# A change to a kernel

A Trainium2 kernel in raw Bass. Each change is traced through the code before it is run; then its result is given, and at the end why.

## The inputs

From the reference program:

~~~python
D_MODEL = 1024
BATCH = 1
SEQ = 256
DEPTH = 2
CHUNK = 64
EPS = 1e-6
ROPE_BASE = 10000.0
RET_HEADS = 4
RET_DIM = 128
RET_VDIM = 128
ATT_HEADS = 8
ATT_DIM = 64
ATT_LEFT_CHUNKS = 8
REL_CLIP = 128
REL_SIZE = CHUNK - 1 + REL_CLIP + 1
SB_HEADS = 16
SB_DIM = 64
SB_BLOCK = 128
N_EXPERTS = 16
N_GROUPS = 4
TOP_K = 2
D_EXPERT = 512
N_EVEN = (DEPTH + 1) // 2
N_ODD = DEPTH // 2
RET_W = RET_HEADS * RET_DIM
RET_VW = RET_HEADS * RET_VDIM
ATT_W = ATT_HEADS * ATT_DIM
EVEN_IN = 2 * RET_W + 2 * RET_VW + 3 * ATT_W
EVEN_MIX = RET_VW + ATT_W
EVEN_SPLITS = (RET_W, 2 * RET_W, 2 * RET_W + RET_VW, 2 * RET_W + 2 * RET_VW,
               2 * RET_W + 2 * RET_VW + ATT_W, 2 * RET_W + 2 * RET_VW + 2 * ATT_W)
SB_W = SB_HEADS * SB_DIM
ODD_IN = 3 * SB_W
HEAD_DIM = 64
N_A_LAYERS = DEPTH // 2
N_B_LAYERS = DEPTH - N_A_LAYERS
MEM_LEN = 256
MEM_HEADS = 4
MEM_W = MEM_HEADS * HEAD_DIM
RWKV_HEADS = (D_MODEL - MEM_W) // HEAD_DIM
RWKV_W = RWKV_HEADS * HEAD_DIM
BLOCK = 128
def setup_inputs(seed=0):
    out = dict(first_inputs(seed))
    for name, value in second_inputs(seed + 1).items():
        if name != "x":
            out[name + "_2"] = value
    return out
def setup_inputs(seed=0):
    import zlib
    import numpy as np
    out = dict(_drawn_inputs(seed))
    spreads = {}
    factors = {'att_q_norm_g': 8.0,
     'att_k_norm_g': 3.64,
     'ffn_pre_norm_2': 4.765,
     'mix_norm_2': 3.517,
     'ffn_post_norm_2': 5.769,
     'mem_norm_2': 8.0,
     'mem_q_norm_2': 8.0,
     'mem_k_norm_2': 8.0,
     'a_w_up_2': 5.368,
     'a_a0_2': 3.176,
     'a_kk_scale_2': 64.0,
     'a_k_a_2': 6.016,
     'a_lnx_g_2': 52.633,
     'a_lnx_b_2': 64.0,
     'b_q_norm_2': 8.0,
     'kv_norm_2': 22.355,
     'kv_k_norm_2': 21.697,
     'rel_bias_2': 17.36}
    for name, (base, spread) in spreads.items():
        noise = np.random.default_rng([zlib.crc32(name.encode()), seed]).standard_normal(out[name].shape)
        drawn = base * np.exp(spread * noise) if base else spread * noise
        out[name] = __import__('jax').numpy.asarray(drawn.astype(out[name].dtype))
    for name, factor in factors.items():
        out[name] = (out[name] * factor).astype(out[name].dtype)
    return out
~~~

## The kernel

This version passes the check below. Parts that the changes do not touch are left out, as marked.

~~~python
from contextlib import ExitStack
import math
import numpy as np
import concourse.bass as bass
from concourse import mybir
F32 = mybir.dt.float32
F32R = mybir.dt.float32r
BF16 = mybir.dt.bfloat16
U32 = mybir.dt.uint32
I32 = mybir.dt.int32
ALU = mybir.AluOpType
ACT = mybir.ActivationFunctionType
AX = mybir.AxisListType
P = 128
T = 256
NT = T // P
D = 1024
KD = D // P
# ... lines 19 to 21 left out
RAW, EXTRA = 3, 3
PIECE = 2048
# ... lines 24 to 31 stand in the diff
NE = 16
DFF = 2816
HC = 256
WIDE = 2 * 512 // HC * 2
SPARSE = 12
MOE_STEPS = WIDE + SPARSE
# ... lines 38 to 43 left out
ADA_W = 6 * D
ADA_PART = ADA_W // 4
ADA_PIECES = KD * ADA_W // PIECE
# ... lines 47 to 50 left out
def constants():
# ... lines 52 to 58 left out
    keep = np.concatenate([
# ... lines 60 to 111 left out
    def add(self, kind, what, free, slot=None, first=None):
# ... lines 113 to 182 left out
    for row in range(KD):
# ... lines 184 to 201 left out
PL = plan()
STAGES = {**PL.gemms, **PL.swi}
NORMS = ["n_mem", "n_even", "n_moe0", "n_odd", "n_moe1", "n_pre0", "n_mix0", "n_post0", "n_kv", "n_mix1", "n_post1"]
SHIFTED = ["n_even", "n_moe0", "n_odd", "n_moe1"]
WHOLE = ["n_even", "n_moe0", "n_moe1"]
SPLITS = {"n_even": 4, "even_mix": 4, "n_moe0": 4, "n_odd": 8, "odd_mix": 8, "n_moe1": 4, "n_pre0": 8, "n_mix0": 8, "a_mix": 4,
          "n_post0": 8, "n_kv": 8, "n_pre1": 8, "n_mix1": 8, "b_mix": 2, "n_post1": 8}
SPLIT_BASE = {nm: sum(list(SPLITS.values())[:i]) for i, nm in enumerate(SPLITS)}
SPLIT_OF = {"even_in": "n_even", "even_out": "even_mix", "odd_in": "n_odd", "odd_out": "odd_mix",
            "a_in": "n_mix0", "a_out": "a_mix", "kv": "n_kv", "b_q": "n_mix1", "b_out": "b_mix"}
HT, XN, PROJ, ROWS, WORK = 0, 2048, 4096, 11264, 15360
POOL = 24576
X_STEPS = {"even_out": "resid", "moe0": "halves", "odd_out": "resid", "moe1": "halves", "pre0": "tokens",
           "a_out": "resid", "post0": "tokens", "pre1": "tokens", "b_out": "resid", "post1": "tokens"}
X_PIECES = {"resid": 2, "halves": 3, "tokens": 3}
X_BASE = {nm: sum(X_PIECES[k] for k in list(X_STEPS.values())[:i]) for i, nm in enumerate(X_STEPS)}
X_NEW = {nm: i + 1 for i, nm in enumerate(X_STEPS)}
# ... lines 219 to 221 left out
def squares(nm):
    if nm not in STREAMED:
        return [(t, 0, D, 0, None) for t in range(NT)]
    src = NORM_OF[nm]
    kind, at, new = X_STEPS[src], X_BASE[src], ("x_new", X_NEW[src])
# ... lines 227 to 241 left out
def build(nc, a, out):
    ctx = ExitStack()
    with ctx:
        def sb(name, shape, dt=F32):
            return ctx.enter_context(nc.sbuf_tensor(name, shape, dt))
        sems = {}
        def sem(name):
            if name not in sems:
                sems[name] = ctx.enter_context(nc.semaphore(name))
            return sems[name]
        scratch_bias = nc.dram_tensor("bias_rows", [20, 512], F32, kind="Internal").ap()
# ... lines 253 to 256 left out
        h_hi = sb("h_hi", [P, KD, T], F32R)
        h_lo = sb("h_lo", [P, KD, T], F32R)
# ... lines 259 to 262 left out
        keep = sb("keep", [P, a["c_keep"].shape[1]])
        gcols = sb("gcols", [P, 17, KD])
        rcols = sb("rcols", [P, 50])
        omu = sb("omu", [P, SHIFT_TILES])
# ... lines 267 to 270 left out
        gains64 = sb("gains64", [P, 8, 64])
# ... lines 272 to 274 left out
        psum = ctx.enter_context(nc.psum_tensor("psum", [P, 8, 512], F32))
        def bank(b, n=1):
            return psum[:, b, :] if n == 1 else psum[:, b:b + n, :].rearrange("p b n -> p (b n)")
        def view(off, *dims):
            n = int(np.prod(dims))
            v = pool[:, off:off + n]
            if len(dims) == 2:
                return v.rearrange("p (a b) -> p a b", a=dims[0])
            if len(dims) == 3:
                return v.rearrange("p (a b c) -> p a b c", a=dims[0], b=dims[1])
            return v
        off = 0
        K = {}
        for nm, w in (("centred", 128), ("ident", 128), ("ones", 128), ("neg_from", 128), ("neg_ones", 128), ("head_cols", 2), ("lower", 16), ("head_slide", 22)):
            K[nm] = keep[:, off:off + w]
            off += w
        ident = K["ident"]
        hT = view(HT, KD, T)
# ... lines 293 to 316 left out
        mem_h = [view(PROJ + 4096, KD, T), view(WORK + 5376, KD, T)]
# ... lines 318 to 324 left out
        NGAIN = {"n_even": mgain[:, 0, :], "n_moe0": mgain[:, 1, :], "n_odd": mgain[:, 2, :],
                 "n_moe1": mgain[:, 3, :], "n_pre0": gcols[:, 4, :], "n_pre1": gcols[:, 5, :],
                 "n_mix0": gcols[:, 6, :], "n_mix1": gcols[:, 7, :], "n_post0": gcols[:, 8, :],
                 "n_post1": gcols[:, 9, :],
                 "n_kv": gcols[:, 12, :]}
        NSHIFT = {"n_even": mcols[:, 0, 0, :], "n_moe0": mcols[:, 0, 2, :], "n_odd": mcols[:, 1, 0, :],
                  "n_moe1": mcols[:, 1, 2, :]}
        NORM_BANKS = {nm: (0, 1, 2, 3) for nm in NORMS}
        for g_, nm in SPLIT_OF.items():
            if nm in NORMS and nm not in ("n_even", "n_kv") and PL.gemms[g_]["base"] % 4 < 2:
                NORM_BANKS[nm] = (4, 5, 6, 7)
        for nm in ("n_moe0", "n_moe1", "n_post0"):
            NORM_BANKS[nm] = (0, 2, 3, 6)
        FIRST_TILE = {src_: nm for nm, src_ in NORM_OF.items() if nm in ("n_moe0", "n_moe1", "n_post0", "n_post1", "n_mix0", "n_mix1")}
        norm_diag = hT[:, KD - 1, :].rearrange("p (t n) -> p t n", t=NT)
        def norm_ps(nm, k):
            return bank(NORM_BANKS[nm][k % 4])[:, T * (k // 4):T * (k // 4) + T]
# ... lines 342 to 401 left out
        gate = view(HT, NT, 768)
# ... lines 403 to 511 left out
        block = ctx.enter_context(nc.Block())
# ... lines 513 to 584 left out
        def _(pl):
# ... lines 586 to 597 left out
              .then_inc(sem("cols_in"), 16)
            pl.dma_start(router_b[:, :], a["router_b"].partition_broadcast(P)).then_inc(sem("cols_in"), 16)
            pl.dma_start(router_w[:, :, :], a["router_w"].rearrange("(k p) n -> p k n", p=P)).then_inc(sem("cols_in"), 16)
            hot = view(WORK + 2176, 4, 512)
            pl.dma_start(hot[:, 0:2, :], a["c_hot_rel"].rearrange("(k p) n -> p k n", p=P)).then_inc(sem("hot_in"), 16)
            pl.dma_start(hot[0:32, 2, :], a["c_hot_t5"]).then_inc(sem("hot_in"), 16)
            pl.dma_start(hot[0:12, 3, :], a["c_ban"]).then_inc(sem("hot_in"), 16)
            pl.dma_start(view(WORK + 4224, 2, 8), a["rel_t"].rearrange("(k p) n -> p k n", p=P)).then_inc(sem("hot_in"), 16)
            pl.dma_start(view(WORK + 4240, 12)[0:32, :], a["rel_bias_2"]).then_inc(sem("hot_in"), 16)
            pl.wait_ge(sem("h_split_lo"), SPLIT_BASE["n_even"] + SPLITS["n_even"])
            mem_weights(1, 0)
            pl.dma_start(view(WORK, 2176), a["c_even"]).then_inc(sem("even_in"), 16)
            pl.wait_ge(sem("bias_rows"), 2)
            pl.dma_start(scratch_bias[0:8, :], view(WORK + 4256, 512)[0:8, :]).then_inc(sem("even_in"), 16)
            pl.dma_start(scratch_bias[8:20, :], view(WORK + 4768, 512)[0:12, :]).then_inc(sem("even_in"), 16)
            pl.wait_ge(sem("even_in"), 48)
# ... lines 614 to 620 stand in the diff
                src = bass.AP(tensor=scratch_bias.tensor, offset=row * 512 + 128 - P * t, ap=[[1, P], [1, n]])
                return pl.dma_start(dst, src)
            pl.wait_ge(sem("mem_ps"), 2)
            pl.wait_ge(sem("rotated"), 1)
            for h in range(8):
# ... lines 626 to 632 stand in the diff
            pl.wait_ge(sem("bias_in"), 272)
# ... lines 634 to 659 left out
            pl.wait_ge(sem("norm_T"), 8 * (NORMS.index("n_mix0") + 1))
# ... lines 661 to 696 left out
        MIX = {"even_mix": [(0, 0), (1, 1), (2, 2), (3, 3)], "a_mix": [(3, 3), (0, 4), (1, 5), (2, 0)], "b_mix": [(0, 0), (1, 1)]}
# ... lines 698 to 702 left out
        for nm, bl in TRS.items():
# ... lines 704 to 709 left out
        def _(pe):
# ... lines 711 to 743 left out
            def norm(nm):
                n = NORMS.index(nm)
# ... lines 746 to 752 stand in the diff
                        m = pe.matmul(norm_ps(nm, k)[:, P * t:P * t + P], NSRC[nm][:, t, P * k:P * k + P], norm_diag[:, t, :],
                                      start=True, stop=True)
                        if t == NT - 1:
                            m.then_inc(sem("norm_T"), 1)
# ... lines 757 to 783 left out
                                        pe.wait_ge(sem("h_split_lo"), SPLIT_BASE[split] + k + 1)
# ... lines 785 to 794 left out
                                        pe.wait_ge(sem("h_split_lo"), SPLIT_BASE[split] + part(d, t))
# ... lines 796 to 803 left out
            def swiglu(nm):
# ... lines 805 to 818 left out
                                pe.wait_ge(sem("h_split_lo"), SPLIT_BASE["n_" + nm] + k + 1)
# ... lines 820 to 841 left out
                gate_up("gate", 0)
                gate_up("up", 0)
                for c in range(1, FFN_CHUNKS):
                    gate_up("gate", c)
                    gate_up("up", c)
                    down(c - 1)
# ... lines 848 to 854 stand in the diff
                jobs, base = JOBS[kind], JOB_BASE[kind]
                probs, probs_t = probs_of(kind)
                for j in range(len(jobs) + 2):
# ... lines 858 to 891 left out
                    if 0 <= j - 1 < len(jobs):
# ... lines 893 to 902 left out
                        for s, sg in enumerate(sg for gr in groups for sg in gr):
                            for kt in range(len(sg["v"])):
                                o = T * s + P * kt
                                m = pe.transpose(turned_ps(j - 1, groups)[:, P * k:P * k + P], flat(probs[(j - 1) % 2])[:, o:o + P], ident)
                                k += 1
                        m.then_inc(sem("att_pt"), 1)
            def sums(col, n):
                third, o = col // PIECE, col % PIECE
                return acc_0[third][:, o:o + n]
            def modulation(columns):
                for j in columns:
                    for k in range(KD):
                        m = pe.matmul(bank(6 if j < 2 else 2)[:, KD * j + k:KD * j + k + 1], sums(D * (0, 1, 3, 4)[j] + P * k, P),
                                      K["ones"][:, 0:1], start=True, stop=True)
                m.then_inc(sem("mod_cols"), 1)
            def gate_row(j, b):
                for h in range(2):
                    m = pe.matmul(bank(b + h), K["ones"], sums(D * (2, 5)[j] + 512 * h, 512), start=True, stop=True)
                m.then_inc(sem("mod_rows"), 1)
            def modulation_1(n):
# ... lines 923 to 931 left out
                else:
# ... lines 933 to 936 left out
                        pe.wait_ge(sem("mod_rows_in"), 2 + n - 1)
# ... lines 938 to 949 stand in the diff
                    if n in (3, 7):
                        pe.wait_ge(sem("mem_w1"), 16 if n == 3 else 32)
                    mem_products(1, n - 3)
            def beside_even(n):
                second_memory(n)
                if n in (9, 11):
                    for e in moved("even_in", 2 if n == 9 else 3):
# ... lines 957 to 961 left out
                    pe.wait_ge(sem("tr_dve"), n // 2 - 4)
# ... lines 963 to 969 stand in the diff
                        pe.matmul(o[:, T:T + P], qk_t[:, 4 + h, P:T], qk_t[:, h, P:T], start=True, stop=True)\
                          .then_inc(sem("ret_scores"), 1)
                if n == 13:
                    for e in moved("even_in", 5):
# ... lines 974 to 986 left out
            def beside_out(n):
# ... lines 988 to 990 left out
                if n == 3:
                    pe.wait_ge(sem("ada_used"), ADA_PIECES)
# ... lines 993 to 1019 stand in the diff
            pe.wait_ge(sem("ada_used"), KD + 8)
            gate_row(0, 6)
            pe.wait_ge(sem("ret_moved"), 2)
            warm(6, 4)
            for e in moved("even_in", 6):
# ... lines 1025 to 1031 left out
                    pe.wait_ge(sem("norm_dve" if k % 2 else "norm_act"), 4 * (2 * layer + 1) + k // 2 + 1)
# ... lines 1033 to 1058 left out
            def moe(nm):
                m_ = PL.swi[nm]
                G0, U0, at, layer = m_["base"], m_["split"], m_["at"], int(nm[-1])
# ... lines 1062 to 1117 left out
                    m.then_inc(sem("gathered"), 1)
                pe.wait_ge(sem("h_split_lo"), SPLIT_BASE["n_" + nm] + 4)
# ... lines 1120 to 1259 left out
                        pe.wait_ge(sem("h_split_lo"), SPLIT_BASE["odd_mix"] + p - 1)
# ... lines 1261 to 1567 left out
        @block.scalar
        def _(act):
            done = [0]
            def step(ins):
# ... lines 1572 to 1581 stand in the diff
                act.activation(mem_vals[l], ps[:, :, 256:512], ACT.Copy)
                act.activation(mem_keys_tok[:, l], ps[:, :, 0:256], ACT.Copy).then_inc(sem("mem_moved"), 1)
            def squares_of(nm):
                n = NORMS.index(nm)
                if nm == "n_even":
                    act.wait_ge(sem("x_in"), 16)
                elif nm == "n_mem":
# ... lines 1589 to 1609 left out
            def norm(nm, between=None):
# ... lines 1611 to 1615 left out
                if nm == "n_moe0":
                    act.wait_ge(sem("mod_moved"), 2)
                if between:
# ... lines 1619 to 1633 stand in the diff
                    if nm in SHIFTED and k % 2 == 0:
                        act.activation(hT[:, k, :], norm_ps(nm, k), ACT.Identity, bias=NSHIFT[nm][:, k:k + 1],
                                       scale=NGAIN[nm][:, k:k + 1]).then_inc(sem("norm_act"), 1)
                    if nm in SHIFTED:
                        act.wait_ge(sem("norm_dve" if k % 2 else "norm_act"), 4 * SHIFTED.index(nm) + k // 2 + 1)
                        act.activation(h_hi[:, k, :], hT[:, k, :], ACT.Copy).then_inc(sem("h_split_hi"), 1)
                    else:
                        act.activation(h_hi[:, k, :], norm_ps(nm, k), ACT.Identity, bias=0.0,
                                       scale=NGAIN[nm][:, k:k + 1]).then_inc(sem("h_split_hi"), 1)
            def gemm(nm, last=None, first=None, after=None):
# ... lines 1644 to 1647 left out
                for c in range(g["n"]):
# ... lines 1649 to 1660 left out
                    ps = bank(pair_of(nm, c))
# ... lines 1662 to 1666 left out
                    if nm == "kv" and c == 2:
                        for k in range(KD):
                            if k >= 4:
                                act.wait_ge(sem("h_split_lo"), SPLIT_BASE["n_pre1"] + k - 3)
                            act.activation(h_hi[:, k, :], norm_ps("n_kv", k), ACT.Identity, bias=0.0,
                                           scale=gcols[:, 5, k:k + 1]).then_inc(sem("h_split_hi"), 1)
# ... lines 1673 to 1675 left out
                    elif kind == "feat":
                        act.activation(flat(dst[:, 0:2, :]), ps, ACT.Copy,
                                       scale=0.125 if c < 2 else 1.0).then_inc(sem("ev_act"), 1)
# ... lines 1679 to 1720 left out
            def mix_split(nm, blocks):
                for i in blocks:
                    b, at = MIX[nm][i]
                    act.wait_ge(sem("mix_ps"), MIX_BASE[nm] + i + 1)
                    act.activation(flat(h_hi[:, 2 * b:2 * b + 2, :]), bank(at), ACT.Copy).then_inc(sem("h_split_hi"), 1)
# ... lines 1726 to 1728 left out
                def split(n):
                    if n < 3 * FFN_CHUNKS:
                        split_piece(nm, n, n)
# ... lines 1732 to 1771 left out
            def modulation_1(n):
                act.wait_ge(sem("mod_rows"), n + 2)
                j, h = (n - 1) // 2, (n - 1) % 2
# ... lines 1775 to 1791 stand in the diff
                    heads(0)
                    even_turned("ret_qk", (2, 3))
                if c == 6:
                    for i in range(2):
                        act.wait_ge(sem("ret_pv"), i + 1)
                        act.activation(xn[:, :, T * i:T * i + T].rearrange("p t (h n) -> p h t n", n=P),
                                       bank(4 + i).rearrange("p (h t n) -> p h t n", h=2, t=NT), ACT.Copy).then_inc(sem("ret_moved"), 1)
# ... lines 1799 to 1807 left out
                    act.wait_ge(sem("bias_rows"), 2)
# ... lines 1809 to 1833 left out
            def moe(nm, norm_nm):
                m_ = PL.swi[nm]
                G0, U0, at, layer = m_["base"], m_["split"], m_["at"], int(nm[-1])
                def split(n):
                    if n < 6 * NE:
                        split_piece(nm, n, n)
                def gathered(k):
                    act.wait_ge(sem("gathered"), 8 * layer + k + 1)
                    gain, shift = NGAIN[norm_nm][:, k:k + 1], NSHIFT[norm_nm][:, k:k + 1]
                    act.activation(slots_a[:, k, :], bank(6)[:, 0:T], ACT.Identity, bias=shift, scale=gain)
                    act.activation(slots_b[:, k, :], bank(6)[:, T:T + P], ACT.Identity, bias=shift, scale=gain)\
                       .then_inc(sem("side_act"), 1)
# ... lines 1846 to 1863 left out
                def slots(r):
                    if r != 1:
                        act.wait_ge(sem("w_used"), U0 + at[("up", WIDE - 1, 0) if r == 0 else ("eup", 3, 1)] + 1)
                        act.wait_ge(sem("side_act"), 5 * layer + 5)
                        act.wait_ge(sem("side_dve"), 5 * layer + 5)
                    src = slots_b if r == 2 else slots_a[:, :, P * r:P * r + P]
                    act.activation(h_hi[:, :, P * (r % 2):P * (r % 2) + P], src, ACT.Copy)\
                       .then_inc(sem("slots_split_hi"), 1)
# ... lines 1872 to 1919 left out
                    act.activation(h_hi[:, p, :], bank(6 + p % 2)[:, 0:T], ACT.Copy).then_inc(sem("h_split_hi"), 1)
# ... lines 1921 to 2062 left out
        def _(dve):
            done = [0]
            def step(ins):
                done[0] += 1
                ins.then_inc(sem("dve_step"), 1)
                dve.wait_ge(sem("dve_step"), done[0])
            def diag_of(nm, tiles=range(NT)):
# ... lines 2070 to 2077 left out
                for t in tiles:
# ... lines 2079 to 2085 left out
                    if nm == "n_even":
                        dve.wait_ge(sem("norm_T"), 8)
                    dve.tensor_scalar(norm_diag[:, t, :], ident, rstd[:, t:t + 1], None, ALU.mult).then_inc(sem("norm_xn"), 1)
            def norm(nm):
                n = NORMS.index(nm)
                if nm == "n_even":
                    dve.wait_ge(sem("mod_moved"), 1)
                else:
                    diag_of(nm, (1,) if nm in FIRST_TILE.values() else range(NT))
# ... lines 2095 to 2109 stand in the diff
                    dve.wait_ge(sem("norm_T"), 8 * n + k + 1)
                    if nm in SHIFTED:
                        m4 = 4 * SHIFTED.index(nm) + k // 2 + 1
                        if k % 2 == 1:
                            dve.tensor_scalar(hT[:, k, :], norm_ps(nm, k), gain, NSHIFT[nm][:, k:k + 1], ALU.mult, ALU.add)\
                               .then_inc(sem("norm_dve"), 1)
                        dve.wait_ge(sem("norm_dve" if k % 2 else "norm_act"), m4)
                        dve.wait_ge(sem("h_split_hi"), SPLIT_BASE[nm] + k + 1)
                        m = dve.tensor_tensor(h_lo[:, k, :], hT[:, k, :], h_hi[:, k, :].bitcast(F32), ALU.subtract)
                    else:
                        dve.wait_ge(sem("h_split_hi"), SPLIT_BASE[nm] + k + 1)
                        m = dve.scalar_tensor_tensor(out=h_lo[:, k, :], in0=norm_ps(nm, k), scalar=gain,
                                                     in1=h_hi[:, k, :].bitcast(F32), op0=ALU.mult, op1=ALU.subtract)
                    m.then_inc(sem("h_split_lo"), 1)
            def gemm(nm, then=None, first=None):
# ... lines 2125 to 2128 left out
                for c in range(g["n"]):
# ... lines 2130 to 2140 left out
                    ps = bank(pair + 1)
# ... lines 2142 to 2163 left out
                    else:
# ... lines 2165 to 2167 left out
                        for ts in ((0, 1), (1, 2)) if c else ((0, 2),):
# ... lines 2169 to 2175 left out
                            ps = psum[:, pair + ts[0]:pair + ts[1], :]
                            if kind == "resid_g":
                                row = grow[dst[0]][0][:, cols].unsqueeze(1)
# ... lines 2179 to 2252 left out
            def split_piece(nm, r, n):
                s = STAGES[nm]
                slot = (s["split"] + r) % 3
# ... lines 2256 to 2263 stand in the diff
                    dve.wait_ge(sem("h_split_hi"), SPLIT_BASE[nm] + i + 1)
                    dve.tensor_tensor(flat(h_lo[:, 2 * b:2 * b + 2, :]), bank(at), flat(h_hi[:, 2 * b:2 * b + 2, :]).bitcast(F32), ALU.subtract)\
                       .then_inc(sem("h_split_lo"), 1)
            def swiglu(nm, then=None, beside=None):
# ... lines 2268 to 2270 left out
                def split(n):
                    if n < 3 * FFN_CHUNKS:
                        split_piece(nm, n, n)
                def product(c):
                    dve.wait_ge(sem("silu_done"), G0 + c + 2)
                    dve.wait_ge(sem("w_used"), U0 + FFN_AT["up", c] + 1)
                    h = hid[c % 2]
                    dve.tensor_tensor(flat(h), flat(h), bank(5 + 2 * (c % 2)), ALU.mult).then_inc(sem("hid_prod"), 1)
                    dve.wait_ge(sem("hid_prod"), P0 + c + 1)
                    dve.tensor_copy(flat(hid_hi[:, c % 2]), flat(h)).then_inc(sem("hid_round"), 1)
                    dve.wait_ge(sem("hid_round"), G0 + c + 1)
                    dve.tensor_tensor(flat(hid_lo[:, c % 2]), flat(h), flat(hid_hi[:, c % 2]).bitcast(F32), ALU.subtract)\
                       .then_inc(sem("hid_ready"), 1)
# ... lines 2284 to 2298 left out
                for q in range(4):
# ... lines 2300 to 2306 left out
                    dve.scalar_tensor_tensor(out=x[:, t, cols], in0=bank(q), scalar=0.5, in1=x[:, t, cols],
                                             op0=ALU.mult, op1=ALU.add).then_inc(sem("x_piece" if q < 3 else "x_new"), 1)
            def mod_cols(layer, halves, n):
                dve.wait_ge(sem("mod_cols"), n)
                ps = bank((2 if n == 2 else 6) if layer == 0 else 3)
                for j in halves:
                    cols = ps[:, 2 * KD * j:2 * KD * j + 2 * KD]
                    dst = mcols[:, layer, 2 * j:2 * j + 2].rearrange("p j k -> p (j k)")
                    if layer == 0:
                        m = dve.tensor_tensor(dst, cols, gcols[:, 13 + 2 * j:15 + 2 * j, :].rearrange("p j k -> p (j k)"), ALU.add)
# ... lines 2317 to 2323 left out
            def ada_piece(n):
                no, row, third = PL.ada_order[n]
                dve.wait_ge(sem(f"landed{PL.pieces[no]['slot']}"), PL.pieces[no]["landed"])
                if row > 0:
                    dve.wait_ge(sem("ada_used"), n)
                if row == 0:
                    dve.tensor_scalar(acc_0[third], piece(no), csilu[:, 0:1], None, ALU.mult).then_inc(sem("ada_used"), 1)
                else:
# ... lines 2332 to 2364 stand in the diff
                co = bc(rope_c[:, t, :].unsqueeze(1), [P, 8, 64])
# ... lines 2366 to 2373 left out
            def bias_row(j, n):
                row = acc_0[1][0:1, 0:D] if j == 0 else acc_0[2][0:1, D:2 * D]
                dve.wait_ge(sem("ada_b_in"), 16 + 16 * j)
                dve.wait_ge(sem("ada_used"), n)
                step(dve.tensor_tensor(row, row, ada_rows[j], ALU.add))
# ... lines 2379 to 2386 stand in the diff
                    rotate(0)
                if c == 3:
                    rotate(1)
                    dve.memset(tiny[:, 160:161], 0.0).then_inc(sem("rotated"), 1)
# ... lines 2391 to 2396 stand in the diff
            for h in range(4):
# ... lines 2398 to 2404 stand in the diff
                    heads_scale(1, rr, P, [])
                if j == 2:
                    for e in moved("even_in", 6):
# ... lines 2408 to 2415 stand in the diff
            mix_split("even_mix", range(4))
# ... lines 2417 to 2426 left out
            def router(layer):
# ... lines 2428 to 2458 left out
                sums, count, rank_g = small[:, 0:8], small[:, 8:12], small[:, 12:16]
# ... lines 2460 to 2508 left out
            def moe(nm, norm_nm, then):
                m_ = PL.swi[nm]
                G0, U0, at, layer = m_["base"], m_["split"], m_["at"], int(nm[-1])
                def split(n):
                    if n < 6 * NE:
                        split_piece(nm, n, n)
                def product(c):
                    dve.wait_ge(sem("silu_done"), G0 + c + 2)
                    dve.wait_ge(sem("w_used"), U0 + at["up", c, 0] + 1)
                    h = hid[c % 2]
                    dve.tensor_tensor(flat(h), flat(h), bank(5), ALU.mult).then_inc(sem("hid_prod"), 1)
                    dve.wait_ge(sem("hid_prod"), 2 * WIDE * layer + 2 * c + 1)
                    if c == 0:
                        dve.wait_ge(sem("comb_act"), layer + 1)
                    dve.tensor_tensor(h[:, :, :], h[:, :, :], bc(comb_b[:, c // 2, :].unsqueeze(1), [P, 2, T]), ALU.mult)\
                       .then_inc(sem("hid_prod"), 1)
                    dve.wait_ge(sem("hid_prod"), 2 * WIDE * layer + 2 * c + 2)
                    dve.tensor_copy(flat(hid_hi[:, c % 2]), flat(h)).then_inc(sem("hid_round"), 1)
                    dve.wait_ge(sem("hid_round"), G0 + c + 1)
                    dve.tensor_tensor(flat(hid_lo[:, c % 2]), flat(h), flat(hid_hi[:, c % 2]).bitcast(F32), ALU.subtract)\
                       .then_inc(sem("hid_ready"), 1)
                def gathered(k):
                    dve.wait_ge(sem("gathered"), 8 * layer + k + 1)
                    gain, shift = NGAIN[norm_nm][:, k:k + 1], NSHIFT[norm_nm][:, k:k + 1]
                    dve.tensor_scalar(slots_a[:, k, :], bank(7)[:, 0:T], gain, shift, ALU.mult, ALU.add)
                    dve.tensor_scalar(slots_b[:, k, :], bank(7)[:, T:T + P], gain, shift, ALU.mult, ALU.add)\
                       .then_inc(sem("side_dve"), 1)
                def ada_part(n):
                    if layer == 0:
                        dve.wait_ge(sem(f"ada1_landed{n % 2}"), 16 * (n // 2) + 16)
                        if n > 3:
                            dve.wait_ge(sem("ada1_used"), n - 3)
                        part = acc[:, ADA_PART * (n % 4):ADA_PART * (n % 4) + ADA_PART]
                        dve.scalar_tensor_tensor(out=part, in0=ada1[n % 2], scalar=csilu[:, n // 4:n // 4 + 1], in1=part,
                                                 op0=ALU.mult, op1=ALU.add).then_inc(sem("ada1_used"), 1)
                if layer == 0:
                    dve.wait_ge(sem("ada_b_in"), 64)
                for n in range(4):
                    split(n)
                    ada_part(n)
                product(0)
                dve.wait_ge(sem("sel_T_ps"), 2 * layer + 2)
# ... lines 2551 to 2574 stand in the diff
                    dve.tensor_tensor(flat(hid_lo[:, e % 2]), bank(2), flat(hid_hi[:, e % 2]).bitcast(F32), ALU.subtract)\
                       .then_inc(sem("hid_ready"), 1)
                def group_done(r):
                    dve.wait_ge(sem("w_used"), U0 + at["edown", 4 * r + 3, 1] + 1)
                    dve.tensor_tensor(y_slots[r], bank((6, 0)[r], 2), grow[layer][1], ALU.mult)\
                       .then_inc(sem("y_weighted"), 1)
                def scattered(u):
                    t, cols = u // 2, slice(512 * (u % 2), 512 * (u % 2) + 512)
# ... lines 2583 to 2594 stand in the diff
                            m = dve.tensor_tensor(y_slots[t], bank(2 * t, 2), grow[layer][1], ALU.mult)
                        m.then_inc(sem("wide_in"), 1)
# ... lines 2597 to 2660 left out
                    dve.wait_ge(sem("h_split_hi"), SPLIT_BASE["odd_mix"] + p + 1)
                    dve.tensor_tensor(h_lo[:, p, :], bank(6 + p % 2)[:, 0:T], h_hi[:, p, :].bitcast(F32), ALU.subtract)\
                       .then_inc(sem("h_split_lo"), 1)
# ... lines 2664 to 2682 left out
            dve.wait_ge(sem("norm_T"), 8 * (NORMS.index("n_mix0") + 1))
# ... lines 2684 to 2819 left out
                dve.wait_ge(sem("h_split_hi"), SPLIT_BASE["n_pre1"] + k + 1)
                dve.scalar_tensor_tensor(out=h_lo[:, k, :], in0=norm_ps("n_kv", k), scalar=gcols[:, 5, k:k + 1],
                                         in1=h_hi[:, k, :].bitcast(F32), op0=ALU.mult, op1=ALU.subtract).then_inc(sem("h_split_lo"), 1)
# ... lines 2823 to 2833 left out
            dve.wait_ge(sem("norm_T"), 8 * (NORMS.index("n_mix1") + 1))
# ... lines 2835 to 2876 left out
~~~

## The check

Each version is built for the chip and then run in the instruction-level simulator with its race detector on. The run must end, and the outputs must be finite and agree with the reference within bounds. A version can fail by a data race, a semaphore race, a deadlock, NaN or inf, wrong values, a read of memory that it has not written, or a refusal by the build. The simulator fills memory that was never written with NaN and refuses most reads of bytes that still belong to an earlier tile.

## Change 1, to the kernel above

~~~diff
--- before.py
+++ after.py
@@ -24,8 +24,7 @@
 CHUNK = 64
 EVEN_W = 3584
 EVEN_ORDER = [0, 1, 4, 5, 2, 6, 3]
-EVEN_ADA = [None] + [(row, 1) for row in range(6)] + [None, None, (6, 1), (7, 1), (0, 2), (1, 2), (2, 2), (3, 2)]\
-    + [(row, 2) for row in range(4, 8)]
+EVEN_ADA = [None, None] + [(row, 1) for row in range(6)] + [None, (6, 1), (7, 1), None, None, None] + [(row, 2) for row in range(8)]
 ODD_W = 3072
 A_W = 2816
 SHIFT_TILES = 20
@@ -614,7 +613,7 @@
             pl.wait_ge(sem("mem_w1"), 16)
             mem_weights(1, 1)
             pl.dma_start(ada_rows[0], a["ada_b"][0:1, 2 * D:3 * D]).then_inc(sem("ada_b_in"), 16)
-            pl.wait_ge(sem("mem_moved"), 3)
+            pl.wait_ge(sem("mem_moved"), 1)
             pl.dma_start(scratch_mem[0][:, 512:1024].rearrange("p (t n) -> p t n", t=NT), mem_vals[0]).then_inc(sem("mem_out"), 16)
             def toeplitz(dst, row, t):
                 n = P * (t + 1)
@@ -626,7 +625,7 @@
                 for t in range(NT):
                     toeplitz(bias_att(h, t), h, t).then_inc(sem("bias_in"), 16)
             pl.dma_start(anti, a["c_anti"]).then_inc(sem("bias_in"), 16)
-            pl.wait_ge(sem("mem_moved"), 4)
+            pl.wait_ge(sem("mem_moved"), 2)
             pl.dma_start(scratch_mem[1][:, 512:1024].rearrange("p (t n) -> p t n", t=NT), mem_vals[1]).then_inc(sem("mem_out"), 16)
             pl.wait_ge(sem("tr_done"), 4)
             pl.dma_start(ada_rows[1], a["ada_b"][0:1, 5 * D:6 * D]).then_inc(sem("ada_b_in"), 16)
@@ -746,7 +745,9 @@
                 for t in range(NT):
                     pe.wait_ge(sem("norm_xn"), 2 * n + t + 1)
                     for k in range(KD):
-                        if nm in ("n_moe0", "n_moe1") and t == NT - 1 and k >= 4:
+                        if nm == "n_mem" and t == NT - 1 and k >= 4:
+                            pe.wait_ge(sem("mem_gain"), k - 3)
+                        elif nm in ("n_moe0", "n_moe1") and t == NT - 1 and k >= 4:
                             pe.wait_ge(sem("norm_dve" if k % 2 else "norm_act"), 4 * SHIFTED.index(nm) + (k - 4) // 2 + 1)
                         elif nm not in ("n_mem", "n_even") and t == NT - 1 and k >= 4:
                             pe.wait_ge(sem("h_split_lo"), SPLIT_BASE[nm] + k - 3)
@@ -848,7 +849,7 @@
                 down(FFN_CHUNKS - 1)
             def warm(n, b):
                 for _ in range(n):
-                    pe.matmul(bank(b)[:, 0:T], ident, gains64[:, 0:4, :], start=True, stop=True)
+                    pe.matmul(bank(b)[:, 0:T], ident, keep[:, 0:T], start=True, stop=True)
             def attention(kind, *ready):
                 for r in ready:
                     pe.wait_ge(sem(r[0]), r[1])
@@ -938,12 +939,23 @@
                     pe.matmul(bank(3), K["ones"], acc[:, D * (2, 5)[j] + 512 * h:D * (2, 5)[j] + 512 * h + 512],
                               start=True, stop=True).then_inc(sem("mod_rows"), 1)
             def mem_products(layer, d):
+                pe.wait_ge(sem("mem_gain"), d + 1)
                 for t in range(NT):
                     m = pe.matmul(bank(4 + 2 * layer + t), mem_h[layer][:, d, P * t:P * t + P], mem_w[layer][d // 4][:, d % 4, :],
                                   start=d == 0, stop=d == KD - 1)
                 if d == KD - 1:
                     m.then_inc(sem("mem_ps"), 1)
             def second_memory(n):
+                if n == 2:
+                    pe.wait_ge(sem("mem_moved"), 1)
+                    pe.wait_ge(sem("cols_in"), 64)
+                    pe.wait_ge(sem("hot_in"), 80)
+                    hot = view(WORK + 2176, 4, 512)
+                    for k in range(2):
+                        m = pe.matmul(bank(4)[0:8, :], view(WORK + 4224, 2, 8)[:, k, :], hot[:, k, :], start=k == 0, stop=k == 1)
+                    m.then_inc(sem("bias_ps"), 1)
+                    pe.matmul(bank(5)[0:12, :], view(WORK + 4240, 12)[0:32, :], hot[0:32, 2, :], start=True, stop=True)\
+                      .then_inc(sem("bias_ps"), 1)
                 if n == 4:
                     pe.wait_ge(sem("bias_rows"), 2)
                 if 3 <= n <= 10:
@@ -963,7 +975,7 @@
                 if n == 12:
                     for e in moved("even_in", 4):
                         pe.wait_ge(sem(e[0]), e[1])
-                    pe.wait_ge(sem("mem_moved"), 4)
+                    pe.wait_ge(sem("mem_moved"), 2)
                     for h in range(4):
                         o = bank(RET_BANKS[h])
                         pe.matmul(o[:, 0:T], qk_t[:, 4 + h, 0:P], qk_t[:, h, :], start=True, stop=True)
@@ -993,27 +1005,19 @@
                     pe.wait_ge(sem("h_split_lo"), SPLIT_BASE["even_mix"] + SPLITS["even_mix"])
                     modulation((2, 3))
             pe.wait_ge(sem("keep_in"), 32)
+            warm(4, 6)
             norm("n_mem")
-            pe.wait_ge(sem("mem_moved"), 1)
             pe.wait_ge(sem("mem_w00"), 16)
             for d in range(4):
                 mem_products(0, d)
-            pe.wait_ge(sem("mem_moved"), 2)
+            pe.wait_ge(sem("mem_gain"), KD)
             norm("n_even")
             pe.wait_ge(sem("mem_w01"), 16)
-            for d in range(4, KD):
-                mem_products(0, d)
+            mem_products(0, 4)
             pe.wait_ge(sem("ada_used"), KD)
             modulation((0, 1))
-            pe.wait_ge(sem("mem_moved"), 3)
-            pe.wait_ge(sem("cols_in"), 64)
-            pe.wait_ge(sem("hot_in"), 80)
-            hot = view(WORK + 2176, 4, 512)
-            for k in range(2):
-                m = pe.matmul(bank(4)[0:8, :], view(WORK + 4224, 2, 8)[:, k, :], hot[:, k, :], start=k == 0, stop=k == 1)
-            m.then_inc(sem("bias_ps"), 1)
-            pe.matmul(bank(5)[0:12, :], view(WORK + 4240, 12)[0:32, :], hot[0:32, 2, :], start=True, stop=True)\
-              .then_inc(sem("bias_ps"), 1)
+            for d in range(5, KD):
+                mem_products(0, d)
             pe.wait_ge(sem("mod_moved"), 1)
             gemm("even_in", beside_even)
             transposed("att_qk")
@@ -1572,10 +1576,12 @@
                 done[0] += 1
                 ins.then_inc(sem("act_step"), 1)
                 act.wait_ge(sem("act_step"), done[0])
-            def mem_gains(l):
+            def mem_gains():
                 for k in range(KD):
-                    m = act.activation(mem_h[l][:, k, :], norm_ps("n_mem", k), ACT.Copy, scale=gcols[:, 10 + l, k:k + 1])
-                m.then_inc(sem("mem_moved"), 1)
+                    act.wait_ge(sem("norm_T"), k + 1)
+                    act.activation(mem_h[0][:, k, :], norm_ps("n_mem", k), ACT.Copy, scale=gcols[:, 10, k:k + 1])
+                    act.activation(mem_h[1][:, k, :], norm_ps("n_mem", k), ACT.Copy, scale=gcols[:, 11, k:k + 1])\
+                       .then_inc(sem("mem_gain"), 1)
             def mem_moved(l):
                 act.wait_ge(sem("mem_ps"), l + 1)
                 ps = psum[:, 4 + 2 * l:6 + 2 * l, :]
@@ -1619,15 +1625,20 @@
                     between()
                 if nm in WHOLE:
                     at = 4 * SHIFTED.index(nm)
+                    def block(b):
+                        act.wait_ge(sem("norm_act"), at + b + 1)
+                        act.wait_ge(sem("norm_dve"), at + b + 1)
+                        act.activation(h_hi[:, 2 * b:2 * b + 2, :], hT[:, 2 * b:2 * b + 2, :], ACT.Copy)\
+                           .then_inc(sem("h_split_hi"), 1)
                     for k in range(0, KD, 2):
                         act.wait_ge(sem("norm_T"), 8 * n + k + 1)
                         act.activation(hT[:, k, :], norm_ps(nm, k), ACT.Identity, bias=NSHIFT[nm][:, k:k + 1],
                                        scale=NGAIN[nm][:, k:k + 1]).then_inc(sem("norm_act"), 1)
-                    for b in range(4):
-                        act.wait_ge(sem("norm_act"), at + b + 1)
-                        act.wait_ge(sem("norm_dve"), at + b + 1)
-                        act.activation(h_hi[:, 2 * b:2 * b + 2, :], hT[:, 2 * b:2 * b + 2, :], ACT.Copy)\
-                           .then_inc(sem("h_split_hi"), 1)
+                        if nm == "n_even":
+                            block(k // 2)
+                    if nm != "n_even":
+                        for b in range(4):
+                            block(b)
                     return
                 for k in range(KD):
                     act.wait_ge(sem("norm_T"), 8 * n + k + 1)
@@ -1775,17 +1786,16 @@
                 act.activation(grow[1][j][:, 512 * h:512 * h + 512], bank(3), ACT.Copy).then_inc(sem("mod_rows_in"), 1)
             squares_of("n_mem")
             act.wait_ge(sem("keep_in"), 32)
-            act.wait_ge(sem("norm_T"), 8)
-            mem_gains(0)
-            mem_gains(1)
+            mem_gains()
             squares_of("n_even")
-            mem_moved(0)
             act.wait_ge(sem("cols_in"), 64)
             split_piece("even_in", 0, 0)
             norm("n_even")
             def even_first(c):
+                if c == 0:
+                    mem_moved(0)
                 if c == 3:
-                    act.wait_ge(sem("ada_used"), KD + 7)
+                    act.wait_ge(sem("ada_used"), KD + 6)
                 if c == 4:
                     even_turned("ret_qk", (0, 1))
                 if c == 5:
@@ -2095,15 +2105,19 @@
                 if nm == "n_moe0":
                     dve.wait_ge(sem("mod_moved"), 2)
                 if nm in WHOLE:
+                    def block(b):
+                        dve.wait_ge(sem("h_split_hi"), SPLIT_BASE[nm] + b + 1)
+                        dve.tensor_tensor(h_lo[:, 2 * b:2 * b + 2, :], hT[:, 2 * b:2 * b + 2, :],
+                                          h_hi[:, 2 * b:2 * b + 2, :].bitcast(F32), ALU.subtract)\
+                           .then_inc(sem("h_split_lo"), 1)
                     for k in range(1, KD, 2):
                         dve.wait_ge(sem("norm_T"), 8 * n + k + 1)
                         dve.tensor_scalar(hT[:, k, :], norm_ps(nm, k), NGAIN[nm][:, k:k + 1], NSHIFT[nm][:, k:k + 1],
                                           ALU.mult, ALU.add).then_inc(sem("norm_dve"), 1)
-                    for b in range(4):
-                        dve.wait_ge(sem("h_split_hi"), SPLIT_BASE[nm] + b + 1)
-                        dve.tensor_tensor(h_lo[:, 2 * b:2 * b + 2, :], hT[:, 2 * b:2 * b + 2, :],
-                                          h_hi[:, 2 * b:2 * b + 2, :].bitcast(F32), ALU.subtract)\
-                           .then_inc(sem("h_split_lo"), 1)
+                        if nm == "n_even" and k > 1:
+                            block(k // 2 - 1)
+                    for b in range(3 if nm == "n_even" else 0, 4):
+                        block(b)
                     return
                 for k in range(KD):
                     gain = NGAIN[nm][:, k:k + 1]
@@ -2256,8 +2270,8 @@
                 dve.wait_ge(sem("w_split_hi"), s["split"] + n + 1)
                 dve.tensor_tensor(w_lo[:, slot, :], piece(s["pieces"][r]), w_hi[:, slot, :].bitcast(F32),
                                   ALU.subtract).then_inc(sem("w_lo"), 1)
-                if nm == "even_in" and n < len(EVEN_ADA) and EVEN_ADA[n]:
-                    ada_piece(KD + n - 2 * (n > 7) - 1)
+                if nm == "even_in" and EVEN_ADA[n]:
+                    ada_piece(KD + n - (n > 8) - 2)
             def mix_split(nm, blocks):
                 for i in blocks:
                     b, at = MIX[nm][i]
@@ -2332,33 +2346,22 @@
                     dve.scalar_tensor_tensor(out=acc_0[third], in0=piece(no), scalar=csilu[:, row:row + 1], in1=acc_0[third],
                                              op0=ALU.mult, op1=ALU.add).then_inc(sem("ada_used"), 1)
             def mem_keys():
-                dve.wait_ge(sem("mem_moved"), 4)
+                dve.wait_ge(sem("mem_moved"), 2)
                 heads(2, [mem_keys_tok.rearrange("p l t (h d) -> p (l t h) d", d=64)], 64, [(0, 8, 4, 0.125), (8, 16, 5, 0.125)])
                 dve.memset(tiny[:, 160:161], 0.0).then_inc(sem("heads_ok"), 1)
             dve.memset(eps, EPS).then_inc(sem("hid_ready"), 1)
             dve.wait_ge(sem("silu_done"), 1)
-            ada_piece(0)
-            ada_piece(1)
+            for n in range(3):
+                ada_piece(n)
             dve.wait_ge(sem("keep_in"), 32)
             diag_of("n_mem")
-            ada_piece(2)
-            ada_piece(3)
+            for n in range(3, 7):
+                ada_piece(n)
             diag_of("n_even")
-            for n in range(4, KD):
-                ada_piece(n)
+            ada_piece(7)
             split_piece("even_in", 0, 0)
             mod_cols(0, (0,), 1)
             norm("n_even")
-            dve.wait_ge(sem("bias_ps"), 2)
-            dve.wait_ge(sem("hot_in"), 80)
-            dve.tensor_copy(view(WORK + 4256, 512)[0:8, :], bank(4)[0:8, :]).then_inc(sem("bias_rows"), 1)
-            dve.tensor_tensor(view(WORK + 4768, 512)[0:12, :], bank(5)[0:12, :], view(WORK + 2176, 4, 512)[0:12, 3, :], ALU.add)\
-               .then_inc(sem("bias_rows"), 1)
-            dve.wait_ge(sem("cols_in"), 64)
-            dve.tensor_tensor(gains64[:, 1, :], gains64[:, 1, :], gains64[:, 0, :], ALU.mult)
-            dve.tensor_tensor(gains64[:, 4:6, :], gains64[:, 4:6, :], gains64[:, 2:4, :], ALU.mult)
-            dve.tensor_tensor(gains64[:, 7, :], gains64[:, 7, :], gains64[:, 6, :], ALU.mult)
-            step(dve.tensor_scalar(omu[:, :], rcols[:, 0:SHIFT_TILES], -1.0, 1.0, ALU.mult, ALU.add))
             def rotate(t):
                 v = proj_e[:, t, 0:1024].rearrange("p (h d) -> p h d", h=8)
                 x1, x2 = v[:, :, 0:64], v[:, :, 64:128]
@@ -2379,8 +2382,19 @@
             qk = [proj_e[:, t, 2048:3072].rearrange("p (h d) -> p h d", h=16) for t in range(NT)]
             rr = [xn[:, t, 0:512].rearrange("p (h d) -> p h d", h=4) for t in range(NT)]
             def even_first(c):
+                if c == 1:
+                    dve.wait_ge(sem("bias_ps"), 2)
+                    dve.wait_ge(sem("hot_in"), 80)
+                    dve.tensor_copy(view(WORK + 4256, 512)[0:8, :], bank(4)[0:8, :]).then_inc(sem("bias_rows"), 1)
+                    dve.tensor_tensor(view(WORK + 4768, 512)[0:12, :], bank(5)[0:12, :], view(WORK + 2176, 4, 512)[0:12, 3, :], ALU.add)\
+                       .then_inc(sem("bias_rows"), 1)
+                    dve.wait_ge(sem("cols_in"), 64)
+                    dve.tensor_tensor(gains64[:, 1, :], gains64[:, 1, :], gains64[:, 0, :], ALU.mult)
+                    dve.tensor_tensor(gains64[:, 4:6, :], gains64[:, 4:6, :], gains64[:, 2:4, :], ALU.mult)
+                    dve.tensor_tensor(gains64[:, 7, :], gains64[:, 7, :], gains64[:, 6, :], ALU.mult)
+                    step(dve.tensor_scalar(omu[:, :], rcols[:, 0:SHIFT_TILES], -1.0, 1.0, ALU.mult, ALU.add))
                 if c == 2:
-                    bias_row(0, KD + 6)
+                    bias_row(0, KD + 5)
                     for e in moved("even_in", 1):
                         dve.wait_ge(sem(e[0]), e[1])
                     dve.wait_ge(sem("even_in"), 48)
@@ -2391,6 +2405,7 @@
                 if c == 5:
                     heads_stats(0, qk, 64)
                 if c == 6:
+                    ada_piece(KD + 8)
                     heads_scale(0, qk, 64, [(8, 16, 1, 0.125)])
                     dve.memset(tiny[:, 160:161], 0.0).then_inc(sem("heads_ok"), 1)
             gemm("even_in", None, even_first)
@@ -2398,7 +2413,7 @@
                 dve.wait_ge(sem("ret_scores"), h + 1)
                 dve.tensor_tensor(ret_s[:, h, :], bank(RET_BANKS[h])[:, 0:384], decay_t[:, h, :], ALU.mult)\
                    .then_inc(sem("ret_decayed"), 1)
-            ada_piece(ADA_PIECES - 5)
+            ada_piece(KD + 9)
             heads_stats(1, rr, P)
             def beside_att(j):
                 if j == 1:
@@ -2408,8 +2423,8 @@
                         dve.wait_ge(sem(e[0]), e[1])
                     dve.tensor_tensor(xn[:, :, 0:512], xn[:, :, 0:512], proj_e[:, :, 1536:2048], ALU.mult)\
                        .then_inc(sem("even_mixed"), 1)
-                if 3 <= j <= 6:
-                    ada_piece(ADA_PIECES - 7 + j)
+                if j == 0 or 3 <= j <= 7:
+                    ada_piece(KD + (8 + j if j else 10))
             attention("att", beside_att)
             bias_row(1, ADA_PIECES)
             split_piece("even_out", 0, 0)
@@ -2551,24 +2566,32 @@
                 dve.tensor_copy(sel_t[:, 2, :], bank(7)[:, 0:T])
                 dve.tensor_copy(comb_slots, bank(7)[:, T:T + 12]).then_inc(sem("side_dve"), 1)
                 split(4)
-                for c in range(1, WIDE):
-                    n = at["gate", c, 0]
-                    split(n + 3)
-                    ada_part(4 * c)
-                    product(c)
-                    ada_part(4 * c + 1)
-                    if 1 < c < 6:
-                        gathered(2 * c - 3)
-                    split(n + 4)
-                    ada_part(4 * c + 2)
-                    split(n + 5)
-                    ada_part(4 * c + 3)
                 def slots(r):
                     dve.wait_ge(sem("slots_split_hi"), 3 * layer + r + 1)
                     cols = slice(P * (r % 2), P * (r % 2) + P)
                     src = slots_b if r == 2 else slots_a[:, :, cols]
                     dve.tensor_tensor(h_lo[:, :, cols], src, h_hi[:, :, cols].bitcast(F32), ALU.subtract)\
                        .then_inc(sem("slots_split"), 1)
+                for c in range(1, WIDE):
+                    n = at["gate", c, 0]
+                    split(n + 3)
+                    if c < WIDE - 1:
+                        ada_part(4 * c)
+                    product(c)
+                    if c < WIDE - 1:
+                        ada_part(4 * c + 1)
+                    if 1 < c < 6:
+                        gathered(2 * c - 3)
+                    split(n + 4)
+                    if c < WIDE - 1:
+                        ada_part(4 * c + 2)
+                        split(n + 5)
+                        ada_part(4 * c + 3)
+                ada_part(4 * WIDE - 4)
+                slots(0)
+                slots(1)
+                split(at["gate", WIDE - 1, 0] + 5)
+                ada_part(4 * WIDE - 3)
                 def turned(e):
                     i = WIDE + e
                     dve.wait_ge(sem("hid_round"), G0 + i + 1)
@@ -2583,12 +2606,14 @@
                     dve.wait_ge(sem("scatter_ps"), 8 * layer + u + 1)
                     dve.tensor_tensor(x[:, t, cols], x[:, t, cols], bank((0, 1, 3, 0)[u]), ALU.add)\
                        .then_inc(sem("scattered"), 1)
-                slots(0)
-                slots(1)
                 for e in range(SPARSE):
                     n = at["egate", e, 0]
                     split(n + 2)
+                    if e == 0:
+                        ada_part(4 * WIDE - 2)
                     split(n + 3)
+                    if e == 0:
+                        ada_part(4 * WIDE - 1)
                     if e == 0:
                         dve.wait_ge(sem("w_used"), U0 + at["down", WIDE - 1, 0] + 1)
                         for t in range(NT):
~~~

### Trace

1. Hunks, in order.
 - EVEN_ADA is re-spaced, and `ada_piece` indices and counts are re-spaced to match.
 - Pool waits on `mem_moved` go 3→1 and 4→2.
 - PE `norm` throttles n_mem on the new semaphore `mem_gain`.
 - `warm` reads `keep[:, 0:T]`, and a `warm(4, 6)` is added.
 - `mem_products` waits `mem_gain`. The bias matmuls (banks 4, 5) move to `second_memory` n == 2, and the PE prologue is reordered.
 - ACT `mem_gains` goes per k, and `mem_moved(0)` goes to c == 0. The ACT wait on `ada_used` goes KD+7→KD+6.
 - n_even in ACT and DVE interleaves the block splits with reads of `norm_ps`.
 - The DVE bias and gains64 work moves to c == 1.
 - In moe, `slots(0)`, `slots(1)` and the last `ada_part` calls move.

2. Ada counts. ADA_PIECES = 8·6144/2048 = 24 and KD = 8. EVEN_ADA now has 2+6+1+2+3+8 = 22 entries. even_in has 7 chunks of 1024·512/(128·2048) = 2 pieces, so n is 0..13.
 - n = 2 gives KD, n = 7 gives KD+5, n = 9 gives KD+9−1−2 = KD+6, and n = 10 gives KD+7. Then c == 6 gives KD+8, the line after the decay loop KD+9, j = 0 KD+10, and j = 3..7 KD+11..KD+15 = 23.
 - Every index appears once and in order. The trip j = 7 must exist for `bias_row(1, ADA_PIECES)`. The old code needed j = 6, and the loop that makes the trips is left out.

3. `bias_row(0, KD + 5)` at c == 2. Does it wait for the last update to `acc_0[1]` before it? If pieces through n = 6 are split by then, KD+4 was the last and its count is KD+5, which fits. Before the change, n = 6 gave KD+5 with count KD+6, which also fits. If n = 7 is split too, the old count still fits (None at 7) but the new one is short by one. The split schedule in DVE `gemm` is left out, so this stays open. So does the purpose of ACT's KD+6.

4. n_mem pipelining. Can PE write a bank that ACT reads? `norm_ps` puts k and k+4 in one bank. All t = 0 writes precede the first `norm_T`. At t = 1, k = 4 waits `mem_gain` 1, and k = 7 waits 4. `mem_gain` rises on the second of the two activations of each k, and the skill page on PSUM gives ScalarE a strict FIFO. PE on k = 4 (bank 0) therefore follows both reads of k = 0. While ACT reads bank 1, PE can be only in bank 0. The wait `k - 3` closes it.
 After that `pe.wait_ge(sem("mem_gain"), KD)` stands before `norm("n_even")`, so all eight banks' halves are free to be rewritten.

5. Warm and prologue. `keep` spans well over 256 columns and is loaded under `keep_in` 32, waited just before. Bank 6 has no earlier reader. `modulation((0, 1))` writes bank 6 while memory sums stay in banks 4 and 5, with start only at d = 0, so no accumulation flag is disturbed. PE waits `mod_moved` 1 before the gemm, and bank 6 is next written by `mem_products(1, 0)` at n = 3.

6. Bias at n == 2. Banks 4 and 5 hold the layer 0 memory product until ACT's `mem_moved(0)` at c == 0, and PE waits `mem_moved` 1. ACT there needs `mem_ps` 1, raised before the gemm. DVE at c == 1 waits `bias_ps` 2 and raises `bias_rows` 2, which PE needs only at n == 4. Pool needs `bias_rows` before `even_in` 48, and DVE wants that at c == 2. No cycle shows. gains64 is no longer read by `warm`. The renumbering of `mem_moved` to 1 and 2 agrees with its two increments and all printed waits.

7. Moe. `ada_part` runs 4c..4c+3 for c < 7, then 28, 29, 30, 31: in order. WIDE = 8. `slots(0)` stands behind ACT's wait for `w_used` on ("up", 7, 0); DVE has already split n+3 and n+4 of c = 7, and made `product(6)`. The gate, up and down pieces that precede that point need nothing later from DVE. `side_dve` 5 is one plus four gathered calls. No cycle is seen in the printed lines.

8. n_even interleaving. Before, ACT did hT for k = 0, 2, 4, 6 and only then raised `h_split_hi`; DVE did k = 1, 3, 5, 7 and only then raised `h_split_lo`. So `h_split_lo` ≥ base+1 meant that every read of `norm_ps` was over. Now:
 - ACT: k = 0 (bank 0), block 0, k = 2 (bank 2), block 1, k = 4 (bank 0), block 2, k = 6 (bank 2), block 3.
 - DVE: k = 1 (bank 1), k = 3 (bank 3), `block(0)` raising `h_split_lo` to base+1, k = 5 (bank 1), `block(1)`, k = 7 (bank 3), `block(2)`, `block(3)`.
 After the first `h_split_lo`, DVE still has to read banks 1 and 3, and ACT may still have banks 0 and 2 to read.

9. Which banks does even_in chunk 0 use, and on what does PE wait?
 - Banks 4 and 5 hold the undrained layer 0 memory product, and ACT's `mem_moved(0)` drains it beside chunk 0.
 - Banks 6 and 7 take `mem_products(1, 0)` at n = 3, one chunk later, with only `mem_gain` and `mem_w1` waited there.
 - That leaves banks 0 to 3, the very ones of `NORM_BANKS["n_even"] = (0, 1, 2, 3)`. The loop that moves other norms to (4, 5, 6, 7) skips n_even by name.
 - The printed PE waits in the gemm are `h_split_lo` ≥ base + k + 1 or base + `part(d, t)`. With SPLITS 4, the first trip asks for about base+1.

10. Following it. PE sees `h_split_lo` = base+1 and issues the start matmul of chunk 0, for t = 0, into the first bank of a pair such as banks 0 and 1, 512 columns. DVE's next instruction reads `norm_ps("n_even", 5)`, bank 1 columns 256..511. ACT may be reading k = 4 in bank 0. Nothing printed makes PE wait for `norm_dve` 3 or `norm_act` 3. With the pair (2, 3), the reads of k = 6 and k = 7 are met the same way. `mod_moved` 1 lies before all of these reads, and `w_lo` of piece 0 comes from a split before `norm`. The PSUM page calls a same-bank, same-quadrant access by two engines a collision, and these are also the same bytes. Only an unprinted wait for all four blocks would close it; `pair_of`, `part` and the lines around 783 to 794 are left out.

11. Weighing. The memory, bias and moe moves close on printed waits. The ada count at c == 2 is open, and would itself be a race. The strongest finding is the lost guarantee that n_even's PSUM reads end before even_in's first matmul. It is met early, and the race detector would report PE's write against DVE's or ACT's read. The forecast is a data race, with the reserve that a hidden full wait in the gemm would let it pass.

Verdict before the run: it fails with a data race (chance of passing: 40 in 100).

### Result

The version failed with a data race.

~~~text
PsumBankConflict: PSUM bank conflict (core 0): PE WRITE(psum) and the earlier Activation READ(psum) both use PSUM bank 0, partitions 0-31, and nothing orders them: the earlier instruction is Activation instruction #33 and engine PE is only synchronized with Activation instructions through #30.
Prior Instruction I-16539 : ACT Activation wait:S[norm_T]>=13 out=[dt.float32@pool_set+1024:[[24576, 128], [1, 256]]] in=[dt.float32@psum_set+256:[[4096, 128], [1, 256]], dt.float32@mcols_set+4:[[64, 128], [1, 1]], dt.float32@mgain_set+4:[[32, 128], [1, 1]], 0] func=ActivationFunctionType.Identity  update:S[norm_act]++1
Current Instruction I-1622 :  PE Matmult wait:S[h_split_lo]>=1 out=[dt.float32@psum_set:[[4096, 128], [1, 512]]] in=[dt.float32r@w_hi_set:[[6144, 128], [1, 512]], dt.float32r@h_hi_set:[[2048, 128], [1, 128]]] start_tensor_calc=True stop_tensor_calc=False tile_size=(128, 128) tile_position=(0, 0) 
~~~

## Trying a fix

Step 10 found it: PE, past `h_split_lo` >= 1, writes bank 0 while Activation #33 (`norm_T` >= 13 = 8 + 4 + 1, so k = 4) reads bank 0 from column 256; PE knows Activation through #30. It must wait for n_even's reads, counted by `norm_act` and `norm_dve`.

~~~diff
--- before.py
+++ after.py
@@ -1020,4 +1020,6 @@
                 mem_products(0, d)
             pe.wait_ge(sem("mod_moved"), 1)
+            pe.wait_ge(sem("norm_act"), 4)
+            pe.wait_ge(sem("norm_dve"), 4)
             gemm("even_in", beside_even)
             transposed("att_qk")
~~~

n_even is first in SHIFTED, so count 4 on each semaphore covers its four reads by ACT and four by DVE. All of banks 0 to 3 are then free, and the block splits stay interleaved. Those reads need nothing from the gemm, so no cycle arises. The main risk is a second fault that this one hid, such as the open count of step 3. Chance of passing: 77 in 100.

The patched version passed the check.

The run confirms that ordering PE after n_even's reads removes the conflict; the patched version was not run on a chip. The patch cures the fault but likely adds more order than needed: if chunk 0 uses banks 0 and 1 (`pair_of` is left out), count 3 on both semaphores would free them. Count 4 gives up overlapping chunk 0's first matmuls with the reads of k = 6 and k = 7.

## Why change 1 failed

The rule comes from the PSUM page of the Trainium skill: two engines' accesses to one bank and quadrant must be ordered, even at different addresses. Before the change, ACT's reads all preceded the first `h_split_hi` and DVE's the first `h_split_lo`, so that one wait protected the banks. On a chip a colliding read mostly returns wrong data and raises `PSUM_COLLISION`, and PE could overwrite the bytes before they are read.

The trace in hindsight. The forecast was right. Steps 8 to 10 decided it. Banks 0 to 3 were reached by elimination, with banks 0 and 1 as an example, since `pair_of` and part of the gemm are left out; the message confirms bank 0 and the wait of 1.

Step 4's "all eight banks' halves" is false: n_mem uses four banks, eight halves; its conclusion stands. Its "While ACT reads bank 1, PE can be only in bank 0" is false too: while ACT reads k = 1, PE may still be writing k = 2 or k = 3 in banks 2 and 3. What holds is that PE is never in the bank that ACT is reading.

Step 10's "Only an unprinted wait for all four blocks would close it" is false. The patch closes it by counting the reads, and its counts can be reached before the last blocks are split. For banks 0 and 1 a wait for three blocks would also do, because ACT's third block follows its read of k = 4 and DVE's third block follows its read of k = 5.

Step 3's doubt about `bias_row(0, KD + 5)` rested on a left-out schedule. The patched version keeps that line and passed, so this check shows no fault there.

To carry over. When a split block is signalled before the remaining norm reads, check whether that semaphore was also what kept the next matmul out of the norm's PSUM banks. When a wait is added to cure it, count which reads must be over before that matmul's own banks are free.
